# A change to a kernel

A Trainium2 kernel in raw Bass. Each change is traced through the code before it is run; then its result is given, and at the end why.

## The inputs

From the reference program:

~~~python
D_MODEL = 1024
BATCH = 1
SEQ = 512
DEPTH = 1
DEC_BATCH = 1
DEC_SEQ = 64
PAST_LEN = 256
CHUNK = 64
Q_BLOCK = 128
N_MEM = 256
FOX_HEADS = 8
FOX_HEAD_DIM = 64
FOX_WIDTH = FOX_HEADS * FOX_HEAD_DIM
MLA_HEADS = 8
MLA_NOPE_DIM = 64
MLA_ROPE_DIM = 32
MLA_V_DIM = 64
MLA_WIDTH = MLA_HEADS * MLA_V_DIM
MLA_Q_RANK = 384
MLA_KV_RANK = 256
MIX_WIDTH = FOX_WIDTH + MLA_WIDTH
MEM_HEADS = 4
MEM_HEAD_DIM = 128
MEM_WIDTH = MEM_HEADS * MEM_HEAD_DIM
D_FF = -(-8 * D_MODEL // (3 * 256)) * 256
ROPE_THETA = 10000.0
RMS_EPS = 1e-6
FORGET_BIAS_INIT = 3.0
FOX_SCALE = FOX_HEAD_DIM ** -0.5
MLA_SCALE = (MLA_NOPE_DIM + MLA_ROPE_DIM) ** -0.5
MEM_SCALE = MEM_HEAD_DIM ** -0.5
IN_SPLITS = (FOX_WIDTH, FOX_WIDTH, FOX_WIDTH, FOX_HEADS, MLA_Q_RANK, MLA_KV_RANK, MLA_ROPE_DIM)
IN_WIDTH = 3 * FOX_WIDTH + FOX_HEADS + MLA_Q_RANK + MLA_KV_RANK + MLA_ROPE_DIM
kernel_name = "hybrid_fox_mla_streaming_step"
~~~

The reference program's inputs, by name, type and shape:

~~~text
x_prompt: float32 [1, 512, 1024]
x_sample: float32 [1, 64, 1024]
mem_prompt: float32 [1, 256, 1024]
cache_fox_k: float32 [1, 1, 256, 8, 64]
cache_fox_v: float32 [1, 1, 256, 8, 64]
cache_fox_logf: float32 [1, 1, 256, 8]
cache_mla_ckv: float32 [1, 1, 256, 256]
cache_mla_kr: float32 [1, 1, 256, 32]
cache_mem_k: float32 [1, 1, 256, 4, 128]
cache_mem_v: float32 [1, 1, 256, 4, 128]
g_mix: float32 [1, 1024]
w_in: float32 [1, 1024, 2216]
b_f: float32 [1, 8]
g_cq: float32 [1, 384]
w_uq: float32 [1, 384, 768]
g_ckv: float32 [1, 256]
w_ukv: float32 [1, 256, 1024]
g_fox_out: float32 [1, 512]
g_mla_out: float32 [1, 512]
w_o: float32 [1, 1024, 1024]
g_mem_src: float32 [1, 1024]
w_mk: float32 [1, 1024, 512]
w_mv: float32 [1, 1024, 512]
g_mem: float32 [1, 1024]
w_mq: float32 [1, 1024, 512]
w_mo: float32 [1, 512, 1024]
g_ffn: float32 [1, 1024]
w_gate: float32 [1, 1024, 2816]
w_up: float32 [1, 1024, 2816]
w_down: float32 [1, 2816, 1024]
g_final: float32 [1024]
~~~

## The kernel

This version passes the check below. Parts that the changes do not touch are left out, as marked.

~~~python
from contextlib import ExitStack
import numpy as np
import concourse.bass as bass
from concourse import mybir
F32 = mybir.dt.float32
F32R = mybir.dt.float32r
BF16 = mybir.dt.bfloat16
ALU = mybir.AluOpType
ACT = mybir.ActivationFunctionType
AX = mybir.AxisListType.X
D = 1024
TP, TS = 512, 64
T = TP + TS
HT = T // 2
PAST = 256
NK = TP + PAST + TS
H, HD = 8, 64
QR, KVR, RD = 384, 256, 32
NM, MH, MD = 256, 4, 128
# ... lines 20 to 27 left out
MLA_SCALE = (HD + RD) ** -0.5
# ... lines 29 to 32 left out
IN_W = 3 * H * HD + H + QR + KVR + RD
# ... lines 34 to 39 left out
B_UQ = B_TAIL + 8
B_UKV = B_UQ + 4
B_WO = B_UKV + 2
B_MKV = B_WO + 8
# ... lines 44 to 51 left out
C_COS = C_ROPE + T
# ... lines 53 to 56 left out
def build(nc, i_, o_, cum_dram):
    end = nc.sbuf_usable_end
    cursor = (nc.sbuf_base + 63) // 64 * 64
    def place(name, shape, dt, at):
        size = int(np.prod(shape[1:])) * (2 if dt == BF16 else 4)
        assert at + size <= end, (name, at, size, end)
        return nc.alloc_sbuf_tensor_at(name, list(shape), dt, offset=at), at + (size + 63) // 64 * 64
    xT, cursor = place("xT", [128, KT, T], F32, cursor)
# ... lines 65 to 68 left out
    rstd, cursor = place("rstd", [128, T], F32, cursor)
# ... lines 70 to 72 left out
    sqacc, cursor = place("sqacc", [128, T], F32, cursor)
    ones, cursor = place("ones", [128, 128], F32, cursor)
    tmp2, cursor = place("tmp2", [128, 2, T], F32, cursor)
    hbase = cursor
    hhi, cursor = place("hhi", [128, KT, T], F32R, hbase)
    hlo, cursor = place("hlo", [128, KT, T], F32R, cursor)
    vbase = cursor
    hidhi, c = place("hidhi", [128, FT, T], F32R, vbase)
    hidlo, c = place("hidlo", [128, FT, T], F32R, c)
    yg, c = place("yg", [128, KT, T], F32, hbase)
    yout, c = place("yout", [128, 2, D], F32, c)
    qraw, c = place("qraw", [128, 4, T], F32, vbase)
    kraw, c = place("kraw", [128, 4, NK], F32, c)
# ... lines 86 to 92 left out
    cqT, c = place("cqT", [128, 3, T], F32, bslot)
    ckvT, c = place("ckvT", [128, 2, NK], F32, c)
# ... lines 95 to 97 left out
    ncum, _ = place("ncum", [8, NK], F32, c)
    probs, c = place("probs", [128, 5, 512], F32, c)
    krT, c = place("krT", [128, NK], F32, c)
    oT, cend = place("oT", [128, 8, T], F32, c)
# ... lines 102 to 107 left out
    ckr, c2 = place("ckr", [128, 2, RD], F32, c2)
    ropt, c2 = place("ropt", [128, 160], F32, c2)
    assert c2 <= cend
    maskb, c = place("maskb", [128, 2, 128], BF16, cend)
    identb, c = place("identb", [128, 128], BF16, c)
    rope, c = place("rope", [128, T], F32, c)
# ... lines 114 to 125 stand in the diff
    vm, c = place("vm", [128, 7, H * HD], F32, c)
# ... lines 127 to 135 stand in the diff
    qmh, c1 = place("qmh", [128, 2, T], F32R, vbase)
    qml, c1 = place("qml", [128, 2, T], F32R, c1)
    kmh, c1 = place("kmh", [128, 2, 512], F32R, c1)
    kml, c1 = place("kml", [128, 2, 512], F32R, c1)
    vmh, c1 = place("vmh", [128, 2, 4, 128], F32R, c1)
    vml, c1 = place("vml", [128, 2, 4, 128], F32R, c1)
# ... lines 142 to 145 left out
    mqT, c = place("mqT", [128, MH, T], F32, c)
# ... lines 147 to 149 left out
    assert c <= end
    mohi, c = place("mohi", [128, MH, T], F32R, hbase)
    molo, c = place("molo", [128, MH, T], F32R, c)
    with ExitStack() as ctx:
# ... lines 154 to 160 left out
        def two(pair):
            return ps[:, 2 * pair:2 * pair + 2, 0:HT]
# ... lines 163 to 168 left out
        w_used = sem("w_used")
# ... lines 170 to 172 left out
        s_sq, s_acc, s_ms = sem("s_sq"), sem("s_acc"), sem("s_ms")
        s_std, s_rstd = sem("s_std"), sem("s_rstd")
        s_ev = sem("s_ev")
# ... lines 176 to 181 left out
        s_tc, s_tcev = sem("s_tc"), sem("s_tcev")
        s_krl = sem("s_krl")
        s_zero, s_vz, s_out = sem("s_zero"), sem("s_vz"), sem("s_out")
        s_chi, s_clo = sem("s_chi"), sem("s_clo")
        s_qcp, s_qr = sem("s_qcp"), sem("s_qr")
        s_vmev, s_qrope = sem("s_vmev"), sem("s_qrope")
        s_krp = sem("s_krp")
# ... lines 189 to 195 left out
        def dmas(b):
            return 7 if B_UQ <= b < B_UKV else 4 if B_UKV <= b < B_WO else 1
        def loaded(b):
            return 16 * sum(dmas(x) for x in range(b % RAWS, b + 1, RAWS))
        NORMS = dict(mix=8, fox=4, mla=4, mem=8, ffn=8, fin=8)
        sq0, acc0, nth = {}, {}, {}
        for k, name in enumerate(NORMS):
            before = list(NORMS.values())[:k]
            nth[name], sq0[name], acc0[name] = k, sum(before), sum(before) + k
        E_QK, E_UQ, E_UKV, E_WO, E_MQ, E_MO, E_DOWN = 0, 8, 16, 20, 28, 32, 40
# ... lines 206 to 210 left out
        class Attn:
            def __init__(self, name, heads):
                self.name, self.heads = name, heads
                self.mem = name == "mem"
                self.prep_a, self.prep_p = sem(f"{name}_prep_a"), sem(f"{name}_prep_p")
                self.prep_va, self.prep_vp = sem(f"{name}_prep_va"), sem(f"{name}_prep_vp")
                self.pv0 = sem(f"{name}_pv0")
                self.qk = sem(f"{name}_qk")
# ... lines 219 to 222 left out
                self.pv, self.oc, self.o = sem(f"{name}_pv"), sem(f"{name}_oc"), sem(f"{name}_o")
                if name == "fox":
# ... lines 225 to 227 left out
                if self.mem:
                    self.pthi_t, self.ptlo_t, self.q, self.k, self.v = mpth, mptl, mqT, mkT, memv
                self.p = mprobs if self.mem else probs
                self.sfree = self.mx if name == "fox" else self.ex
            def cols(self, u):
                if self.mem:
# ... lines 234 to 242 left out
            def blocks(self, u):
                return 2 if self.mem else (u + 1 if u < 4 else 3)
# ... lines 245 to 247 left out
            def kept(self, t, u):
                n = self.blocks(u)
                if self.mem:
# ... lines 251 to 257 left out
        FOX, MLA, MEM = Attn("fox", H), Attn("mla", H), Attn("mem", MH)
        def need(eng, s, value, i=0, per=0):
            if isinstance(i, int):
                if value + per * i > 0:
                    eng.wait_ge(s, value + per * i)
            else:
                eng.wait_ge(s, i * per + value)
        small_loads = [
# ... lines 266 to 273 left out
            (rope[:, :], i_["consts"][:, C_ROPE:C_ROPE + T]),
# ... lines 275 to 290 left out
        def _(pe):
# ... lines 292 to 296 left out
            def a_block(b, kn, k0, xh, xl, pair, first, last, wait_k=None, weights=None):
                for k in range(kn):
                    if wait_k is not None:
                        pe.wait_ge(s_hlo, wait_k + k + 1)
                    for half in range(2):
                        cols = slice(half * HT, half * HT + HT)
                        w = (weights or (lambda lo, k: wv(b, lo, kn, 128)[:, k, :]))
                        mm = product(ps[:, 2 * pair + half, 0:HT], b, ((w(0, k), w(1, k)),
                                     (xh[:, k0 + k, cols], xl[:, k0 + k, cols])),
                                     first and k == 0, last and k == kn - 1)
                return mm
            def mean_square(name):
                pe.wait_ge(s_acc, acc0[name] + 1 + NORMS[name])
                for half in range(2):
                    mm = nc.tensor.matmul(ps[:, 6 + half, 0:HT], ones[:, :], sqacc[:, half * HT:half * HT + HT],
                                          start=True, stop=True)
                mm.then_inc(s_ms, 1)
# ... lines 314 to 322 left out
            def qk_body(i, first):
                for c in range(4):
                    b = B_QK + c
                    need(pe, w_lo, b + 1, i, 4)
                    need(pe, s_ev, E_QK + c - 1, i, 4)
                    a_block(b, KT, 0, hhi, hlo, c % 2, True, True,
                            N_MIX if first and c == 0 else None).then_inc(w_used, 1)
            pe.wait_ge(s_x, KT)
            mean_square("mix")
# ... lines 332 to 334 left out
            pe.wait_ge(s_rstd, nth["mix"] + 1)
# ... lines 336 to 339 left out
            def b_block(b, kn, k0, width, banks, xh, xl, cols, first, last):
                for k in range(kn):
                    for tt, bank in enumerate(banks):
                        a, n = cols(tt)
                        mm = product(ps[0:n, bank, 0:width], b,
                                     ((xh[:, k0 + k, a:a + n], xl[:, k0 + k, a:a + n]),
                                      (wv(b, 0, kn, width)[:, k, :], wv(b, 1, kn, width)[:, k, :])),
                                     first and k == 0, last and k == kn - 1)
                return mm
            tokens = lambda tt: (128 * tt, tok(tt))
            pe.wait_ge(s_ev, E_QK + 8)
            for c in range(4):
                pe.wait_ge(w_lo, B_V + c + 1)
                b_block(B_V + c, 2, 2 * c, 512, range(TT), hhi, hlo, tokens, c == 0, c == 3).then_inc(w_used, 1)
# ... lines 354 to 360 left out
            for g in range(2):
                pe.wait_ge(s_vev, TT) if g == 0 else pe.wait_ge(s_tail, TT)
                for c in range(4):
                    b = B_TAIL + 4 * g + c
                    pe.wait_ge(w_lo, b + 1)
                    b_block(b, 2, 2 * c, TG, range(TT), hhi, hlo, tokens, c == 0, c == 3).then_inc(w_used, 1)
# ... lines 367 to 385 left out
            for j in range(3):
                at = 1024 * ((j + 1) % 2)
                if j >= 1:
                    pe.wait_ge(s_tcev, j)
# ... lines 390 to 394 left out
            for j in range(3):
                at = 1024 * (j % 2)
                pe.wait_ge(s_tcev, 3 + j)
                c0, w = (H + QR + 128 * j, 128) if j < 2 else (H + QR + KVR, RD)
# ... lines 399 to 403 left out
                nc.tensor.transpose(flat[0:w, at + TP + PAST:at + NK], nat[0:TS, 4, c0:c0 + w],
                                    ident[0:TS, 0:TS]).then_inc(s_tc, 1)
            def attention(A):
                h_all = A.heads
                def scores(i, s):
                    u, c = s % 5, s // 5
                    if u == 0:
                        need(pe, A.prep_a, c + 1, i, 2)
# ... lines 412 to 414 left out
                    q = slice(128 * u, 128 * u + nq)
                    if A.mem:
                        ks = slice(0, 256) if u < 4 else slice(256, 512)
                        qt, kt = (qmh[:, c, q], qml[:, c, q]), (kmh[:, c, ks], kml[:, c, ks])
                        product(out, None, (qt, kt), True, True).then_inc(A.qk, 1)
                        return
                    ks = slice(0, A.cols(u)) if u < 4 else slice(TP, NK)
                    qt, kt = (qh[:, c, q], ql[:, c, q]), (kh[:, c, ks], kl[:, c, ks])
                    masked = A.name == "fox" or u < 4
                    mm = product(out, None, (qt, kt), True, not masked)
                    if masked:
                        n = nq
                        m = maskb[:, 0 if A.name == "fox" else 1, 0:n]
                        mm = nc.tensor.matmul(out[:, A.cols(u) - n:A.cols(u)], identb[:, 0:n], m, start=False, stop=True)
                    mm.then_inc(A.qk, 1)
                def turn(i, s):
# ... lines 431 to 433 left out
                    n = A.rows(u) if A.mem else 128
# ... lines 435 to 438 left out
                def values(i, c):
                    need(pe, A.ptlo, 5 * c + 5, i, 10)
                    need(pe, A.prep_va, c + 1, i, 2)
# ... lines 442 to 444 left out
                    for kb in range(2 if A.mem else 4):
                        for lo in range(2):
                            t = A.ptlo_t if lo else A.pthi_t
                            if A.mem:
                                rhs, out = t[:, 512 * kb:512 * kb + 512], ps[:, 5, 0:512]
                                mm = nc.tensor.matmul(out, vmh[:, hc, kb, :], rhs, start=(kb == 0 and lo == 0), stop=(kb == 1 and lo == 1))
                                if lo == 0:
                                    nc.tensor.matmul(out, vml[:, hc, kb, :], rhs, start=False, stop=False)
                            else:
                                rhs, out = t[:, 512 * kb:512 * kb + 512 - 128 * kb], ps[:, 5, 128 * kb:512]
                                mm = nc.tensor.matmul(out, vh[:, hc, kb, :], rhs, start=(kb == 0 and lo == 0), stop=(kb == 3 and lo == 1))
                        if kb == (1 if A.mem else 0):
                            mm.then_inc(A.pv0, 1)
                    n = 2 if A.mem else 3
                    at = 1024 if A.mem else 13 * 128
                    for kb in range(n):
                        for lo in range(2):
                            t = A.ptlo_t if lo else A.pthi_t
                            rhs, out = t[:, at + TS * kb:at + TS * kb + TS], ps[:, 6, 0:TS]
                            v = vmh[:, hc, 2 + kb, :] if A.mem else vh[:, hc, 4 + kb, :]
                            mm = nc.tensor.matmul(out, v, rhs, start=(kb == 0 and lo == 0), stop=(kb == n - 1 and lo == 1))
                            if A.mem and lo == 0:
                                nc.tensor.matmul(out, vml[:, hc, 2 + kb, :], rhs, start=False, stop=False)
                    mm.then_inc(A.pv, 1)
                def pair(i, first):
                    for s in range(10):
                        scores(i, s)
                        if not (first and s < 3):
                            turn(i, s - 3)
                        if s % 5 == 4 and not (first and s == 4):
                            values(i, s // 5 - 1)
                pair(0, True)
                if h_all // 2 > 2:
                    with pe.Fori(1, h_all // 2 - 1) as i:
                        pair(i, False)
                pair(h_all // 2 - 1, False)
                turn(h_all // 2, -3)
                turn(h_all // 2, -2)
                turn(h_all // 2, -1)
# ... lines 484 to 490 stand in the diff
                for c in range(2):
                    n = uq_n + c
                    if n >= 2:
                        pe.wait_ge(s_ev, E_UQ + n - 1)
                    if n == 0:
                        pe.wait_ge(s_clo, 5)
                    mm = a_block(B_UQ + j, 3, 0, cqhi, cqlo, n % 2, True, True,
                                 weights=lambda lo, k: wv(B_UQ + j, lo, 3, 256)[:, k, 128 * c:128 * c + 128])
                    if c == 0:
# ... lines 500 to 505 stand in the diff
                for q in range(2):
                    n = 2 * g + q
                    pe.wait_ge(s_ev, E_UKV + n - 1)
                    for half in range(2):
                        cols = slice(416 * half, 416 * half + 416)
                        for k in range(2):
                            w = [wv(b, lo, 2, 512)[:, k, 128 * q:128 * q + 128] for lo in range(2)]
                            mm = product(ps[:, 2 * (n % 2) + half, 0:416], b, (w, (ckvhi[:, k, cols], ckvlo[:, k, cols])),
                                         k == 0, k == 1)
                    mm.then_inc(s_qr, 1)
                for t in range(7):
                    m = 7 * g + t
# ... lines 518 to 523 stand in the diff
                                     ((ckvhi[:, k, 128 * t:128 * t + rows], ckvlo[:, k, 128 * t:128 * t + rows]), w),
                                     k == 0, k == 1)
                    mm.then_inc(w_used if t == 6 else s_mt, 1)
            pe.wait_ge(s_ev, E_UKV + 4)
            pe.wait_ge(s_vmev, 14)
            attention(MLA)
            mean_square("mla")
            def a_loop(base, e0, n0, xh, xl, kn, iters):
                def body(i, first):
                    for c in range(4):
                        need(pe, w_lo, base + c + 1, i, 4)
                        need(pe, s_ev, e0 + c - 1, i, 4)
                        a_block(base + c, kn, 0, xh, xl, c % 2, True, True,
                                n0 if first and c == 0 else None).then_inc(w_used, 1)
# ... lines 538 to 541 left out
            a_loop(B_WO, E_WO, N_OUT, hhi, hlo, KT, 2)
            for kt in range(KT):
                if kt == 0:
                    pe.wait_ge(s_memin, 16 * 3)
                    pe.wait_ge(s_ev, E_WO + 8)
# ... lines 547 to 551 left out
            mean_square("mem")
            for w in range(2):
                for c in range(4):
# ... lines 555 to 558 left out
                    elif c == 0:
                        pe.wait_ge(s_std, nth["mem"] + 1)
                    b_block(b, 2, 2 * c, 512, (4 + 2 * w, 5 + 2 * w), memT_h, memT_l, tokens, c == 0, c == 3)\
                        .then_inc(w_used, 1)
# ... lines 563 to 570 left out
            pe.wait_ge(s_ev, E_MQ + 4)
            attention(MEM)
            pe.wait_ge(MEM.o, MH)
            a_loop(B_MO, E_MO, None, mohi, molo, 4, 2)
            pe.wait_ge(s_ev, E_MO + 8)
            mean_square("ffn")
            def ffn(i, first):
                for c in range(4):
# ... lines 579 to 581 left out
                    else:
                        need(pe, s_hf, c // 2 - 1, i, 2)
                        if first and c == 3:
                            pe.wait_ge(s_std, nth["ffn"] + 1)
                    a_block(B_FF + c, KT, 0, hhi, hlo, c, True, True,
                            N_FFN if first and c == 0 else None).then_inc(w_used, 1)
# ... lines 588 to 592 left out
            def down(i, c2):
                k0 = 0
                for c, kn in enumerate(DOWN_K):
                    need(pe, w_lo, B_DOWN + 4 * c2 + c + 1, i, 8)
                    if c == 0:
                        need(pe, s_ev, E_DOWN + c2 - 1, i, 2)
                    a_block(B_DOWN + c, kn, k0, hidhi, hidlo, c2, c == 0, c == 3).then_inc(w_used, 1)
# ... lines 600 to 603 left out
            mean_square("fin")
            for tt in range(TT):
                if tt >= 2:
                    pe.wait_ge(s_yev, tt - 1)
                elif tt == 0:
                    pe.wait_ge(s_yg, KT)
                    pe.wait_ge(s_ev, E_DOWN + 8)
# ... lines 611 to 615 left out
                if tt == 0:
                    pe.wait_ge(s_rstd, nth["fin"] + 1)
# ... lines 618 to 622 left out
        def _(act):
            copy = ACT.Copy
            def split(c, i=0, per=0):
                act.wait_ge(w_load[c % RAWS], loaded(c) + i * (16 * per // RAWS) if per else loaded(c))
                need(act, w_used, c - SLOTS + 1, i, per)
                nc.scalar.activation(whi[:, c % SLOTS, :], wraw[:, c % RAWS, :], copy).then_inc(w_hi, 1)
# ... lines 629 to 632 left out
            def square(name, j, src, i=0, per=0):
                need(act, s_acc, acc0[name] + j, i, per)
                nc.scalar.activation(tmp2[:, j % 2, :], src, ACT.Square).then_inc(s_sq, 1)
            def std(name, n):
                act.wait_ge(s_ms, nth[name] + 1)
                act.wait_ge(s_const, 1)
                nc.scalar.activation(halves(rstd[:, :]), two(3), ACT.Sqrt, bias=small[:, S_EPS:S_EPS + 1],
                                     scale=1.0 / n).then_inc(s_std, 1)
# ... lines 641 to 646 stand in the diff
            act.wait_ge(s_acc, 1)
            for j in range(KT):
                act.wait_ge(s_tx, j + 1)
                nc.scalar.activation(xT[:, j, :], flat[:, 1024 * (j % 2):1024 * (j % 2) + T], copy).then_inc(s_x, 1)
                act.wait_ge(s_x, j + 1)
# ... lines 652 to 655 left out
            std("mix", D)
# ... lines 657 to 659 left out
            for tt in range(TT):
# ... lines 661 to 664 left out
                nc.scalar.activation(kout[0:n, tt % 2, :], ps[0:n, 5 + tt % 2, :], copy).then_inc(s_kout, 1)
# ... lines 666 to 679 left out
            act.wait_ge(s_std, 1)
# ... lines 681 to 692 left out
            nc.scalar.activation(ncum[:, 0:TP], ps[0:8, 5, :], copy, scale=-1.0)
            nc.scalar.activation(ncum[:, TP:NK], ps[0:8, 6, 0:NK - TP], copy, scale=-1.0).then_inc(s_ncum, 1)
            act.wait_ge(s_ncum, 1)
            act.dma_start(cum_dram, ncum[:, :]).then_inc(s_cumd, 16)
            act.wait_ge(s_logf, 1)
            lf = ropt[:, 120:160].rearrange("p (t h) -> p t h", h=H)
            with nc.allow_non_contiguous_dma(reason="rows of 8"):
                store(o_["p_fox_logf"].rearrange("(t p) n -> p t n", p=128), lf[:, 0:4, :])
                store(o_["s_fox_logf"], lf[0:TS, 4, :])
# ... lines 702 to 707 stand in the diff
                nc.scalar.activation(cqT[:, j, :], flat[:, at:at + T], copy, scale=gains[:, G_CQ + j:G_CQ + j + 1])\
                    .then_inc(s_tcev, 1)
            for j in range(3):
                act.wait_ge(s_tc, 5 + j)
                at = 1024 * (j % 2)
                if j < 2:
                    nc.scalar.activation(ckvT[:, j, :], flat[:, at:at + NK], copy).then_inc(s_tcev, 1)
                else:
                    nc.scalar.activation(krT[0:RD, :], flat[0:RD, at:at + NK], copy)
                    nc.scalar.activation(krT[64:64 + RD, :], flat[0:RD, at:at + NK], copy).then_inc(s_tcev, 1)
            store(o_["p_mla_ckv"].rearrange("(t p) n -> p t n", p=128), nat[:, 0:4, H + QR:H + QR + KVR])
# ... lines 719 to 747 stand in the diff
                    need(act, A.mx, s + 1, i, 10)
                    if A.name != "fox":
                        need(act, A.tr, s - 4, i, 10)
                    src = A.p[0:n, u, 0:w] if A.name == "fox" else A.score(s)
                    nc.scalar.activation(A.p[0:n, u, 0:w], src, ACT.Exp, bias=small[0:n, S_NMAX + u:S_NMAX + u + 1],
                                         scale=-1.0 if A.name == "fox" else 1.0,
                                         accum_out=small[0:n, S_SUM + u:S_SUM + u + 1]).then_inc(A.ex, 1)
                def turned_hi(i, s):
# ... lines 756 to 759 left out
                    if u == 1:
                        need(act, A.pv, c, i, 2)
                    nc.scalar.activation(A.kept(A.pthi_t, u), A.turned(s), copy).then_inc(A.pthi, 1)
                def out(i, c):
                    need(act, A.pv, c + 1, i, 2)
                    if A.mem:
                        nc.scalar.activation(mohi[:, 2 * i + c, :], flat[:, 5 * 512:5 * 512 + T], copy).then_inc(A.oc, 1)
                        return
                    need(act, A.o, c, i, 2)
                    nc.scalar.activation(osum[:, :], flat[64:128, 5 * 512:5 * 512 + T], copy).then_inc(A.oc, 1)
                def pair(i, first, last):
                    for s in range(10):
                        if s % 5 == 4:
                            expo(i, s)
                        if not (first and s < 4):
                            turned_hi(i, s - 4)
# ... lines 776 to 789 stand in the diff
                        pair(i, False, False)
                pair(np_ - 1, False, True)
                turned_hi(np_, -4)
                out(np_, -2)
                for s in (-3, -2, -1):
                    turned_hi(np_, s)
# ... lines 796 to 819 stand in the diff
                    rows = 128 if t < 6 else TS
# ... lines 821 to 834 stand in the diff
                square("mla", j, oT[:, 4 + j, :])
            std("mla", 512)
            act.dma_start(memn[:, :, :], i_["mem_prompt"].rearrange("(t p) n -> p t n", p=128)).then_inc(s_memin, 16)
            act.dma_start(memk[:, 2:4, :], i_["cache_mem_k"].rearrange("(t p) n -> p t n", p=128)).then_inc(s_memin, 16)
            act.dma_start(memv[:, 2:4, :], i_["cache_mem_v"].rearrange("(t p) n -> p t n", p=128)).then_inc(s_memin, 16)
            act.wait_ge(w_used, B_UKV + 2)
            for j in range(KT):
                act.wait_ge(s_onorm, j + 1)
                nc.scalar.activation(hhi[:, j, :], oT[:, j, :], copy).then_inc(s_hhi, 1)
            def update(name, base, iters, squares=True):
                act.wait_ge(s_acc, acc0[name] + 1)
                with act.Fori(0, iters) as i:
                    for c in range(4):
                        need(act, s_ev, {"mem": E_WO, "ffn": E_MO}[name] + c + 1, i, 4)
                        need(act, s_acc, acc0[name] + c, i, 4)
# ... lines 850 to 852 left out
            act.wait_ge(s_acc, acc0["mla"] + 5)
# ... lines 854 to 860 left out
            update("mem", B_WO, 2)
            act.wait_ge(s_kt, TT + KT)
            for kt in range(KT):
# ... lines 864 to 866 left out
                nc.scalar.activation(memT_h[:, kt, :], flat[:, at:at + NM], copy, scale=gains[:, G_SRC + kt:G_SRC + kt + 1])\
                    .then_inc(s_mth, 1)
            std("mem", D)
            act.wait_ge(w_used, B_WO + 8)
# ... lines 871 to 876 left out
            for m in range(MH):
                act.wait_ge(s_mkt, m + 1)
                nc.scalar.activation(mkT[:, m, :], ps[:, m, :], copy).then_inc(s_mktev, 1)
            for c in range(4):
                split(B_MQ + 4 + c)
            act.wait_ge(s_ev, E_MQ + 4)
            act.wait_ge(s_mktev, MH)
            attention(MEM)
# ... lines 885 to 887 left out
            std("ffn", D)
            act.wait_ge(s_out, 16 * N_OUT_ALL)
            assert outs[0] == N_OUT_ALL
            with act.Fori(0, FT // 2) as i:
                for f in range(2):
# ... lines 893 to 896 left out
                    nc.scalar.activation(hidhi[:, 2 * i + f, :], tmp2[:, 1, :], copy).then_inc(s_hidhi, 1)
                    split(B_FF + 5 + 2 * f, i, 4)
            act.wait_ge(s_acc, acc0["fin"] + 1)
            act.wait_ge(w_used, B_DOWN)
            def final_tile(i):
                nc.scalar.activation(yg[:, i, :], xT[:, i, :], copy, scale=gains[:, bass.ds(i + G_FIN, 1)])\
                    .then_inc(s_yg, 1)
            with act.Fori(0, 7) as i:
                for c in range(4):
                    split(B_DOWN + 4 + c, i, 4)
                need(act, s_ev, E_DOWN + 1, i, 1)
                need(act, s_acc, acc0["fin"] + 1, i, 1)
                nc.scalar.activation(tmp2[:, 0, :], xT[:, i, :], ACT.Square).then_inc(s_sq, 1)
                final_tile(i)
            act.wait_ge(s_ev, E_DOWN + 8)
            act.wait_ge(s_acc, acc0["fin"] + 8)
            nc.scalar.activation(tmp2[:, 0, :], xT[:, 7, :], ACT.Square).then_inc(s_sq, 1)
            final_tile(7)
            std("fin", D)
            act.wait_ge(s_rcol, 2)
            for tt in range(TT):
# ... lines 918 to 921 left out
                nc.scalar.activation(yout[0:n, tt % 2, :], flat[0:n, 1024 * (tt % 2):1024 * (tt % 2) + D], copy,
# ... lines 923 to 925 left out
        def _(dve):
# ... lines 927 to 929 left out
            def start_norm(name):
                need(dve, s_ms, nth[name])
                v.memset(sqacc[:, :], 0.0).then_inc(s_acc, 1)
            def accumulate(name, j, i=0, per=0, slot=None):
                need(dve, s_sq, sq0[name] + j + 1, i, per)
                need(dve, s_acc, acc0[name] + 1 + j, i, per)
                v.tensor_tensor(sqacc[:, :], sqacc[:, :], tmp2[:, j % 2 if slot is None else slot, :], ALU.add)\
                    .then_inc(s_acc, 1)
            def reciprocal_std(name):
                dve.wait_ge(s_std, nth[name] + 1)
                v.reciprocal(rstd[:, :], rstd[:, :]).then_inc(s_rstd, 1)
                dve.wait_ge(s_rstd, nth[name] + 1)
# ... lines 942 to 949 left out
            for j in range(KT):
                operand_lo(j, N_MIX, G_MIX)
                accumulate("mix", j)
            reciprocal_std("mix")
            for j in range(8):
                dve.wait_ge(w_used, B_QK + j + 1)
                if j < 4:
                    v.scalar_tensor_tensor(halves(qraw[:, j, :]), two(j % 2), FOX_SCALE, halves(rstd[:, :]),
                                           ALU.mult, ALU.mult).then_inc(s_ev, 1)
                else:
                    b, rest = 2 * (j % 2), TP - HT
                    v.tensor_tensor(kraw[:, j - 4, 0:HT], ps[:, b, 0:HT], rstd[:, 0:HT], ALU.mult)
                    v.tensor_tensor(kraw[:, j - 4, HT:TP], ps[:, b + 1, 0:rest], rstd[:, HT:TP], ALU.mult)
                    v.tensor_tensor(kraw[:, j - 4, TP + PAST:NK], ps[:, b + 1, rest:HT], rstd[:, TP:T], ALU.mult)\
                        .then_inc(s_ev, 1)
# ... lines 965 to 972 left out
            v.memset(vraw[64:128, 6, :], 0.0).then_inc(s_vz, 1)
            dve.wait_ge(w_used, B_V + 4)
# ... lines 975 to 977 left out
            for g in range(2):
                dve.wait_ge(w_used, B_TAIL + 4 * g + 4)
# ... lines 980 to 1019 left out
            v.memset(probs[0:TS, 4, 320:384], 0.0).then_inc(s_vz, 1)
            def attention(A):
                def maxima(i, s):
                    u, c = s % 5, s // 5
                    n, w = A.rows(u), A.cols(u)
                    need(dve, A.qk, s + 1, i, 10)
                    nmax = small[0:n, S_NMAX + u:S_NMAX + u + 1]
                    if A.name == "fox":
# ... lines 1028 to 1033 left out
                        v.tensor_tensor_reduce(A.p[0:n, u, 0:w], A.score(s), nck[0:n, c, at:at + w], -1.0, BIG,
# ... lines 1035 to 1052 left out
                def out(i, c):
                    need(dve, A.oc, c + 1, i, 2)
                    o = flat[:, 5 * 512:5 * 512 + T]
                    if A.mem:
# ... lines 1057 to 1059 left out
                    v.tensor_tensor(oT[64 * p:64 * p + 64, A.o0 + (i - 1 if c < 0 else i), :], o[0:64], osum[:, :], ALU.add)\
                        .then_inc(A.o, 1)
                def pair(i, first):
                    for s in range(10):
                        if not (first and s < 5):
                            turned_lo(i, s - 5)
# ... lines 1066 to 1072 stand in the diff
                if np_ > 2:
                    with dve.Fori(1, np_ - 1) as i:
                        pair(i, False)
                pair(np_ - 1, False)
                normalise(np_, -1)
                out(np_, -2)
# ... lines 1079 to 1082 left out
            def group_norm(name, o0):
                start_norm(name)
                for j in range(4):
                    accumulate(name, j)
                reciprocal_std(name)
                for j in range(4):
                    v.scalar_tensor_tensor(oT[:, o0 + j, :], oT[:, o0 + j, :], gains[:, G_OUT + o0 + j:G_OUT + o0 + j + 1],
                                           rstd[:, :], ALU.mult, ALU.mult).then_inc(s_onorm, 1)
# ... lines 1091 to 1104 stand in the diff
                a, b = slice(r0, r0 + 32), slice(r0 + 32, r0 + 64)
                pr = two(n % 2)
                v.tensor_tensor(halves(tmp2[a, 1, :]), pr[b], halves(rope[b, :]), ALU.mult)
                v.tensor_tensor(halves(qm[a, n, :]), pr[a], halves(rope[a, :]), ALU.mult).then_inc(s_ev, 1)
                dve.wait_ge(s_ev, E_UQ + n + 1)
                v.tensor_tensor(qm[a, n, :], qm[a, n, :], tmp2[a, 1, :], ALU.add).then_inc(s_qrope, 1)
            v.memset(vm[64:128, 6, :], 0.0).then_inc(s_vz, 1)
            for n in range(4):
                dve.wait_ge(s_qr, 4 + n + 1)
                b = 2 * (n % 2)
                v.tensor_copy(km[:, n, :].rearrange("p (a b) -> p a b", a=2), ps[:, b:b + 2, 0:416]).then_inc(s_ev, 1)
            reciprocal_std("fox")
# ... lines 1117 to 1119 left out
            attention(MLA)
# ... lines 1121 to 1124 left out
            def update(name, base):
                start_norm(name)
                with dve.Fori(0, 2) as i:
                    for c in range(4):
                        need(dve, w_used, base + c + 1, i, 4)
                        x = xT[:, 4 * i + c, :]
                        v.tensor_tensor(halves(x), two(c % 2), halves(x), ALU.add).then_inc(s_ev, 1)
                        accumulate(name, c, i, 4)
            update("mem", B_WO)
# ... lines 1134 to 1142 left out
            reciprocal_std("mem")
            dve.wait_ge(s_mrstd, 1)
            for w, t_ in enumerate((memk, memv)):
                dve.wait_ge(w_used, B_MKV + 4 * w + 4)
                for t in range(2):
                    v.tensor_scalar(t_[:, t, :], ps[:, 4 + 2 * w + t, :], rcol[:, 5 + t:6 + t], None, ALU.mult).then_inc(s_mkv, 1)
            for j in range(4):
                dve.wait_ge(w_used, B_MQ + j + 1)
                v.scalar_tensor_tensor(halves(mqT[:, j, :]), two(j % 2), MEM_SCALE, halves(rstd[:, :]), ALU.mult, ALU.mult)\
                    .then_inc(s_ev, 1)
            attention(MEM)
# ... lines 1154 to 1158 left out
            with dve.Fori(0, FT // 2) as i:
                for t in range(2):
                    need(dve, w_used, B_FF + 2 * t + 1, i, 4)
                    v.tensor_tensor(halves(tmp2[:, 0, :]), two(2 * t), halves(rstd[:, :]), ALU.mult).then_inc(s_gr, 1)
                    need(dve, w_used, B_FF + 2 * t + 2, i, 4)
# ... lines 1164 to 1173 left out
            def last_update(i, c):
                need(dve, w_used, B_DOWN + 4 * c + 4, i, 8)
                x = xT[:, 2 * i + c, :]
                v.tensor_tensor(halves(x), two(c), halves(x), ALU.add).then_inc(s_ev, 1)
                accumulate("fin", c, i, 2, slot=0)
# ... lines 1179 to 1184 left out
        def _(pool):
            g = nc.gpsimd
            def rest(c, i=0, per=0):
                need(pool, w_hi, c + 1, i, per)
                g.tensor_tensor(wlo[:, c % SLOTS, :], wraw[:, c % RAWS, :], whi[:, c % SLOTS, :].bitcast(F32),
                                ALU.subtract).then_inc(w_lo, 1)
            def rests(first, count):
                with pool.Fori(0, count // 4) as i:
                    for c in range(4):
                        rest(first + c, i, 4)
            def preps(A):
                def prep(i, p):
                    r = slice(64 * p, 64 * p + 64)
                    head = 2 * i + p
                    if A.mem:
                        q, k = (qml[:, p, :], A.q[:, head, :], qmh[:, p, :]), (kml[:, p, :], A.k[:, head, :], kmh[:, p, :])
                        vl, vv, vhi = vml[:, p, :, :], A.v[:, :, bass.ts(head, 128)], vmh[:, p, :, :]
                    else:
                        rq = r if A.name == "fox" else slice(0, 128)
                        q = (ql[rq, p, :], A.q[rq, i if A.name == "fox" else head, :], qh[rq, p, :])
                        k = (kl[r, p, :], A.k[r, i, :], kh[r, p, :])
                        vl, vv, vhi = vh[:, p, :, 64:128], A.v[:, :, bass.ts(head, 64)], vh[:, p, :, 0:64]
                    need(pool, A.prep_vp, p, i, 2)
                    need(pool, A.prep_a, p + 1, i, 2)
                    g.tensor_tensor(q[0], q[1], q[2].bitcast(F32), ALU.subtract).then_inc(A.prep_p, 1)
                    need(pool, A.prep_p, 2 * p + 1, i, 4)
                    g.tensor_tensor(k[0], k[1], k[2].bitcast(F32), ALU.subtract).then_inc(A.prep_p, 1)
                    need(pool, A.prep_p, 2 * p + 2, i, 4)
                    need(pool, A.prep_va, p + 1, i, 2)
                    g.tensor_tensor(vl, vv, vhi.bitcast(F32), ALU.subtract).then_inc(A.prep_vp, 1)
                for p in range(2):
                    prep(0, p)
                with pool.Fori(1, A.heads // 2) as i:
                    for p in range(2):
                        prep(i, p)
            rests(0, B_UKV)
            pool.wait_ge(w_used, B_UQ)
# ... lines 1222 to 1230 stand in the diff
            g.tensor_tensor(kl[64:64 + RD, 0, :], krT[64:64 + RD, :], kh[64:64 + RD, 0, :].bitcast(F32), ALU.subtract)\
                .then_inc(s_krl, 1)
            pool.wait_ge(s_krl, 1)
            g.tensor_tensor(kl[0:RD, 1, :], krT[0:RD, :], kh[0:RD, 1, :].bitcast(F32), ALU.subtract)\
# ... lines 1235 to 1240 stand in the diff
        @block.sync
        def _(sp):
            def slot(c, k=None, n=None):
                r = wraw[:, c % RAWS, 0:k * n]
                return r.rearrange("p (k n) -> p k n", k=k)
            def load(c, src, i=0, per=0):
# ... lines 1247 to 1254 left out
            def columns(w, first, last, base):
                for i0 in ([0] if first == 0 else []):
                    for c in range(4):
                        load(base + c, w[:, 128 * c:128 * c + 128])
                with sp.Fori(max(first, 1), last) as i:
                    for c in range(4):
                        load(base + c, w[:, bass.ds(512 * i + 128 * c, 128)], i, 4)
# ... lines 1262 to 1278 left out
            sp.wait_ge(w_used, B_UQ)
            for c in range(2):
                sp.dma_start(nck[:, c, :], cum_dram[c:c + 1, :].to_broadcast([128, NK])).then_inc(s_nck[c], 16)
            with sp.Fori(1, H // 2) as i:
                for c in range(2):
                    need(sp, FOX.mx, 5 * c - 5, i, 10)
                    sp.dma_start(nck[:, c, :], cum_dram[bass.ds(2 * i + c, 1), :].to_broadcast([128, NK]))\
                        .then_inc(s_nck[c], 16)
            for g in range(2):
                b = B_UKV + g
# ... lines 1289 to 1294 left out
            columns(i_["w_o"], 0, 2, B_WO)
# ... lines 1296 to 1300 left out
            with sp.Fori(0, FT // 2) as i:
                for c in range(4):
                    load(B_FF + c, i_["w_up" if c % 2 else "w_gate"][:, bass.ds(256 * i + 128 * (c // 2), 128)], i, 4)
            with sp.Fori(0, KT) as i:
                k0 = 0
                for c, kn in enumerate(DOWN_K):
                    load(B_DOWN + c, i_["w_down"][128 * k0:128 * (k0 + kn), bass.ds(128 * i, 128)], i, 4)
# ... lines 1308 to 1315 left out
def constants():
# ... lines 1317 to 1323 left out
    half = RD // 2
# ... lines 1325 to 1329 left out
    for r0 in (0, 64):
        c[r0:r0 + 32, C_ROPE:C_ROPE + T] = np.concatenate([cos, cos], 1).T * sc
        c[r0 + 32:r0 + 64, C_ROPE:C_ROPE + T] = np.concatenate([-sin, sin], 1).T * sc
# ... lines 1333 to 1337 left out
def kernel(x_prompt, x_sample, mem_prompt, cache_fox_k, cache_fox_v, cache_fox_logf, cache_mla_ckv, cache_mla_kr,
# ... lines 1339 to 1354 left out
    outs = dict(y_prompt=(TP, D), y_sample=(TS, D), p_fox_k=(TP, 512), p_fox_v=(TP, 512), p_fox_logf=(TP, H),
                p_mla_ckv=(TP, KVR), p_mla_kr=(TP, RD), p_mem_k=(NM, 512), p_mem_v=(NM, 512), s_fox_k=(TS, 512),
                s_fox_v=(TS, 512), s_fox_logf=(TS, H), s_mla_ckv=(TS, KVR), s_mla_kr=(TS, RD))
# ... lines 1358 to 1360 left out
    cum = nc.dram_tensor("gate_sums", (H, NK), F32, kind="Internal").ap()
# ... lines 1362 to 1372 left out
~~~

## The check

Each version is built for the chip and then run in the instruction-level simulator with its race detector on. The run must end, and the outputs must be finite and agree with the reference within bounds. A version can fail by a data race, a semaphore race, a deadlock, NaN or inf, wrong values, a read of memory that it has not written, or a refusal by the build. The simulator fills memory that was never written with NaN and refuses most reads of bytes that still belong to an earlier tile. The race detector takes semaphore waits and drains, with what follows from them, as order. Queue order serves between TensorE's matmuls and transposes, except in the row-tile case below; on another engine it does not order a compute instruction's write after an earlier compute instruction's read, whatever the distance. It also counts as data races, when nothing orders them, two engines on one PSUM bank and 32-partition quadrant, reads included; two matmuls from different row tiles of one tiling mode into one bank and quadrant; and two Pool instructions in which different Q7 cores both read or both write the same 16 partitions, the cores being counted from each operand's start partition. A wait on an engine's compute instruction covers its earlier compute instructions. Most reads of SBUF or PSUM bytes last written under another tensor's name are refused, padding included.

## Change 1, to the kernel above

~~~diff
--- before.py
+++ after.py
@@ -114,12 +114,14 @@
     osum, c = place("osum", [64, T], F32, c)
     maskf, c = place("maskf", [128, 2, 128], F32, c)
     kout, _ = place("kout", [128, 2, H * HD], F32, bslot + 13696)
-    qh, c = place("qh", [128, 2, T], F32R, hbase)
+    kh, c = place("kh", [128, 2, NK], F32R, hbase)
+    kl, c = place("kl", [128, 2, NK], F32R, c)
+    ckv_base = hbase + 2 * 3 * T * 4
+    assert c <= ckv_base
+    vh, c = place("vh", [128, 2, 7, 128], F32R, ckv_base)
+    nck, c = place("nck", [128, 2, NK], F32, c)
+    qh, c = place("qh", [128, 2, T], F32R, c)
     ql, c = place("ql", [128, 2, T], F32R, c)
-    kh, c = place("kh", [128, 2, NK], F32R, c)
-    kl, c = place("kl", [128, 2, NK], F32R, c)
-    vh, c = place("vh", [128, 2, 7, 128], F32R, c)
-    nck, c = place("nck", [128, 2, NK], F32, c)
     assert c <= vbase
     qm, c = place("qm", [128, H, T], F32, vbase)
     km, c = place("km", [128, 4, NK], F32, c)
@@ -127,9 +129,10 @@
     assert c <= bslot
     cqhi, c = place("cqhi", [128, 3, T], F32R, hbase)
     cqlo, c = place("cqlo", [128, 3, T], F32R, c)
+    assert c == ckv_base
     ckvhi, c = place("ckvhi", [128, 2, NK], F32R, c)
     ckvlo, c = place("ckvlo", [128, 2, NK], F32R, c)
-    assert c <= vbase
+    assert c <= ckv_base + 2 * 7 * 128 * 4 + 2 * NK * 4
     memT_h, c = place("memT_h", [128, KT, NM], F32R, vbase)
     memT_l, c = place("memT_l", [128, KT, NM], F32R, c)
     memn, c = place("memn", [128, 2, D], F32, c)
@@ -484,7 +487,6 @@
                 values(h_all // 2, -1)
             pe.wait_ge(s_tcev, 7)
             attention(FOX)
-            mean_square("fox")
             for j in range(4):
                 pe.wait_ge(w_lo, B_UQ + j + 1)
                 uq_n = 2 * j
@@ -500,6 +502,7 @@
                         mm.then_inc(s_qr, 1)
                     else:
                         mm.then_inc(w_used, 1)
+            mean_square("fox")
             for g in range(2):
                 b = B_UKV + g
                 pe.wait_ge(w_lo, b + 1)
@@ -518,6 +521,8 @@
                     rows = 128 if t < 6 else TS
                     if m >= 4:
                         pe.wait_ge(s_vmev, m - 3)
+                    elif m == 2:
+                        pe.wait_ge(s_std, nth["fox"] + 1)
                     for k in range(2):
                         w = [wv(b, lo, 2, 512)[:, k, 256:512] for lo in range(2)]
                         mm = product(ps[0:rows, 4 + m % 4, 0:256], b,
@@ -641,6 +646,31 @@
             def operand(j, n0, src, gain):
                 nc.scalar.activation(hhi[:, j, :], src[:, j, :], copy, scale=gains[:, gain + j:gain + j + 1])\
                     .then_inc(s_hhi, 1)
+            def prep(A, i, c, parts="qk"):
+                p = c % 2
+                need(act, A.qk, 5 * c - 5, i, 10)
+                pair = i + c // 2
+                head = 2 * i + c
+                r = slice(64 * p, 64 * p + 64)
+                if "q" in parts:
+                    if A.mem:
+                        nc.scalar.activation(qmh[:, p, :], A.q[:, head, :], copy)
+                    elif A.name == "fox":
+                        nc.scalar.activation(qh[r, p, :], A.q[r, pair, :], copy)
+                    else:
+                        nc.scalar.activation(qh[:, p, :], A.q[:, head, :], copy)
+                if "k" in parts:
+                    if A.mem:
+                        nc.scalar.activation(kmh[:, p, :], A.k[:, head, :], copy).then_inc(A.prep_a, 1)
+                    else:
+                        nc.scalar.activation(kh[r, p, :], A.k[r, pair, :], copy).then_inc(A.prep_a, 1)
+            def prep_v(A, i, c):
+                p, head = c % 2, 2 * i + c
+                need(act, A.pv, c - 1, i, 2)
+                if A.mem:
+                    nc.scalar.activation(vmh[:, p, :, :], A.v[:, :, bass.ts(head, 128)], copy).then_inc(A.prep_va, 1)
+                else:
+                    nc.scalar.activation(vh[:, p, :, 0:64], A.v[:, :, bass.ts(head, 64)], copy).then_inc(A.prep_va, 1)
             for n, (dst, src) in enumerate(small_loads):
                 act.dma_start(dst, src).then_inc(s_in2, 16)
             act.wait_ge(s_in, 16 * N_IN)
@@ -702,6 +732,11 @@
             act.wait_ge(s_tc, 1)
             nc.scalar.activation(kraw[:, :, TP:TP + PAST], flat[:, 0:1024].rearrange("p (h n) -> p h n", h=4), copy)\
                 .then_inc(s_tcev, 1)
+            act.wait_ge(s_zero, 4)
+            act.wait_ge(s_vz, 1)
+            act.wait_ge(s_tcev, 1)
+            prep(FOX, 0, 0)
+            prep_v(FOX, 0, 0)
             for j in range(3):
                 act.wait_ge(s_tc, 2 + j)
                 at = 1024 * ((j + 1) % 2)
@@ -719,29 +754,7 @@
             store(o_["s_mla_ckv"], nat[0:TS, 4, H + QR:H + QR + KVR])
             store(o_["p_mla_kr"].rearrange("(t p) n -> p t n", p=128), nat[:, 0:4, H + QR + KVR:TAIL_W])
             store(o_["s_mla_kr"], nat[0:TS, 4, H + QR + KVR:TAIL_W])
-            def attention(A):
-                def prep(i, c):
-                    p = c % 2
-                    need(act, A.qk, 5 * c - 5, i, 10)
-                    pair = i + c // 2
-                    head = 2 * i + c
-                    r = slice(64 * p, 64 * p + 64)
-                    if A.mem:
-                        nc.scalar.activation(qmh[:, p, :], A.q[:, head, :], copy)
-                        nc.scalar.activation(kmh[:, p, :], A.k[:, head, :], copy).then_inc(A.prep_a, 1)
-                        return
-                    if A.name == "fox":
-                        nc.scalar.activation(qh[r, p, :], A.q[r, pair, :], copy)
-                    else:
-                        nc.scalar.activation(qh[:, p, :], A.q[:, head, :], copy)
-                    nc.scalar.activation(kh[r, p, :], A.k[r, pair, :], copy).then_inc(A.prep_a, 1)
-                def prep_v(i, c):
-                    p, head = c % 2, 2 * i + c
-                    need(act, A.pv, c - 1, i, 2)
-                    if A.mem:
-                        nc.scalar.activation(vmh[:, p, :, :], A.v[:, :, bass.ts(head, 128)], copy).then_inc(A.prep_va, 1)
-                    else:
-                        nc.scalar.activation(vh[:, p, :, 0:64], A.v[:, :, bass.ts(head, 64)], copy).then_inc(A.prep_va, 1)
+            def attention(A, prepared=False):
                 def expo(i, s):
                     u = s % 5
                     n, w = A.rows(u), A.cols(u)
@@ -776,14 +789,17 @@
                         if s % 5 < 4:
                             expo(i, s)
                         if s % 5 == 0 and not (last and s == 5):
-                            prep(i, s // 5 + 1)
-                        if s % 5 == 1 and not first:
+                            prep(A, i, s // 5 + 1, "q")
+                        if s % 5 == 1 and not (last and s == 6):
+                            prep(A, i, s // 5 + 1, "k")
+                        if s % 5 == 2 and not first:
                             out(i, s // 5 - 2)
-                        if s % 5 == 2 and not (first and s == 2):
-                            prep_v(i, s // 5)
+                        if s % 5 == 3 and not (first and s == 3):
+                            prep_v(A, i, s // 5)
                 np_ = A.heads // 2
-                prep(0, 0)
-                prep_v(0, 0)
+                if not prepared:
+                    prep(A, 0, 0)
+                    prep_v(A, 0, 0)
                 pair(0, True, False)
                 if np_ > 2:
                     with act.Fori(1, np_ - 1) as i:
@@ -796,24 +812,23 @@
                 out(np_, -1)
             act.wait_ge(s_out, 16 * N_OUT_NAT)
             assert outs[0] == N_OUT_NAT
-            act.wait_ge(s_zero, 4)
             act.wait_ge(s_vz, 2)
-            attention(FOX)
+            attention(FOX, prepared=True)
+            for j in range(3):
+                nc.scalar.activation(cqhi[:, j, :], cqT[:, j, :], copy).then_inc(s_chi, 1)
+            for j in range(2):
+                nc.scalar.activation(ckvhi[:, j, :], ckvT[:, j, :], copy).then_inc(s_chi, 1)
             act.wait_ge(s_acc, acc0["fox"] + 1)
             act.wait_ge(FOX.o, H)
             for j in range(4):
                 square("fox", j, oT[:, j, :])
-            std("fox", 512)
-            for j in range(3):
-                nc.scalar.activation(cqhi[:, j, :], cqT[:, j, :], copy).then_inc(s_chi, 1)
-            for j in range(2):
-                nc.scalar.activation(ckvhi[:, j, :], ckvT[:, j, :], copy).then_inc(s_chi, 1)
             for j in range(4):
                 for c in range(2):
                     n = 2 * j + c
                     act.wait_ge(s_qr, j + 1) if c == 0 else act.wait_ge(w_used, B_UQ + j + 1)
                     nc.scalar.activation(halves(qm[:, n, :]), two(n % 2), copy, scale=MLA_SCALE).then_inc(s_qcp, 1)
                 split(B_UQ + 4 + j)
+            std("fox", 512)
             for g in range(2):
                 for t in range(7):
                     act.wait_ge(s_mt, 6 * g + t + 1) if t < 6 else act.wait_ge(w_used, B_UKV + g + 1)
@@ -821,14 +836,19 @@
                     nc.scalar.activation(vm[0:rows, t, 256 * g:256 * g + 256], ps[0:rows, 4 + (7 * g + t) % 4, 0:256], copy)\
                         .then_inc(s_vmev, 1)
                 split(B_UKV + 4 + g)
-            act.wait_ge(s_zero, 6)
+                if g == 0:
+                    act.wait_ge(s_zero, 6)
+                    nc.scalar.activation(kh[64:64 + RD, 0, :], krT[64:64 + RD, :], copy)
+                    nc.scalar.activation(kh[0:RD, 1, :], krT[0:RD, :], copy).then_inc(s_krp, 1)
+                    act.wait_ge(s_qrope, 1)
+                    act.wait_ge(s_ev, E_UKV + 1)
+                    prep(MLA, 0, 0)
             act.wait_ge(s_vz, 3)
-            nc.scalar.activation(kh[64:64 + RD, 0, :], krT[64:64 + RD, :], copy)
-            nc.scalar.activation(kh[0:RD, 1, :], krT[0:RD, :], copy).then_inc(s_krp, 1)
             act.wait_ge(s_qrope, H)
             act.wait_ge(s_ev, E_UKV + 4)
             act.wait_ge(s_vmev, 14)
-            attention(MLA)
+            prep_v(MLA, 0, 0)
+            attention(MLA, prepared=True)
             act.wait_ge(s_acc, acc0["mla"] + 1)
             act.wait_ge(MLA.o, H)
             for j in range(4):
@@ -1066,7 +1086,7 @@
                         maxima(i, s)
                         if not (first and s < 1):
                             normalise(i, s - 1)
-                        if s % 5 == 1 and not first:
+                        if s % 5 == 2 and not first:
                             out(i, s // 5 - 2)
                 np_ = A.heads // 2
                 pair(0, True)
@@ -1091,14 +1111,14 @@
             dve.wait_ge(s_out, 16 * N_OUT_NAT)
             attention(FOX)
             start_norm("fox")
-            for j in range(4):
-                accumulate("fox", j)
             for j in range(3):
                 dve.wait_ge(s_chi, j + 1)
                 v.tensor_tensor(cqlo[:, j, :], cqT[:, j, :], f(cqhi[:, j, :]), ALU.subtract).then_inc(s_clo, 1)
             for j in range(2):
                 dve.wait_ge(s_chi, 3 + j + 1)
                 v.tensor_tensor(ckvlo[:, j, :], ckvT[:, j, :], f(ckvhi[:, j, :]), ALU.subtract).then_inc(s_clo, 1)
+            for j in range(4):
+                accumulate("fox", j)
             for n in range(8):
                 dve.wait_ge(s_qcp, n + 1)
                 r0 = 64 if n % 2 == 0 else 0
@@ -1222,9 +1242,9 @@
             for t in (qh, ql, kh, kl):
                 g.memset(t[:, :, :].bitcast(F32), 0.0).then_inc(s_zero, 1)
             preps(FOX)
-            for b in range(B_UKV, B_WO + 4):
+            for b in range(B_UKV, B_WO + 2):
                 rest(b)
-            pool.wait_ge(w_used, B_WO)
+            pool.wait_ge(w_used, B_UKV)
             for t in (kh, kl):
                 g.memset(t[:, :, :].bitcast(F32), 0.0).then_inc(s_zero, 1)
             pool.wait_ge(s_krp, 1)
@@ -1235,6 +1255,8 @@
                 .then_inc(s_krl, 1)
             pool.wait_ge(s_krl, 2)
             preps(MLA)
+            rest(B_WO + 2)
+            rest(B_WO + 3)
             rests(B_WO + 4, B_MO + 4 - (B_WO + 4))
             preps(MEM)
             rests(B_MO + 4, B_END - (B_MO + 4))
~~~

### Trace

1. Hunks in order.
- Layout: kh, kl, vh, nck, qh, ql are reordered over the h region, with `ckv_base` at hbase + 13824.
- Asserts: cqhi/cqlo must end at `ckv_base`, and ckvhi/ckvlo must end by the end of nck.
- PE: `mean_square("fox")` (banks 6, 7) moves from before the UQ blocks to after them.
- PE: at m == 2 a wait on s_std is added.
- ACT: `prep` and `prep_v` become outer functions, split into parts q and k.
- ACT: `prep(FOX, 0, 0)` and `prep_v(FOX, 0, 0)` move before the cq transposes' evictions, behind s_zero 4, s_vz 1 and s_tcev 1.
- ACT pair: q at u = 0, k at u = 1, out at u = 2, prep_v at u = 3.
- ACT after FOX: cqhi/ckvhi copies come first, then the squares, the qm copies, then `std("fox", 512)`.
- ACT in UKV: the krT copies and `prep(MLA, 0, 0)` come after g = 0, and prep_v after the loop.
- DVE: out moves to u = 2; the cqlo/ckvlo subtractions come before the four `accumulate("fox", j)`.
- Pool: rests stop at B_WO + 2, the memsets wait w_used B_UKV, and two rests follow preps(MLA).

2. Layout in bytes from hbase. kh takes 0..6656 and kl ends at 13312, under 13824. vh is 7168 bytes, to 20992; nck 6656, to 27648; qh 4608, to 32256; ql ends at 36864. The h region is 2 × 8 × 576 × 4 = 36864, so `c <= vbase` holds exactly. cqhi and cqlo take 6912 each, ending at 13824. ckvhi ends at 20480 and ckvlo at 27136, under 27648. The asserts hold, and qh/ql now lie clear of every cq/ckv tensor.

3. May the early FOX prep write kh and qh while PE still reads hhi? ACT waits `s_zero` 4, and Pool issues those memsets after `pool.wait_ge(w_used, B_UQ)`, which ends the last h matmul. Pool first needs w_hi for all blocks up to B_UKV; no split stands between the new wait and the old one, so the same splits are already issued. No cycle arises there.

4. Are the sources of that prep written? kraw's cached columns are ACT's own, covered by `act.wait_ge(s_tcev, 1)`. qraw and the other kraw columns reach ACT through s_tc: PE waited `s_ev, E_QK + 8` before the V blocks. DVE's vraw tiles come through `pe.wait_ge(s_vev, TT)` and s_tc, and the memset rows through s_vz 1. The wait for the cached vraw DMA is in omitted lines and stays unjudged.

5. After FOX, may ACT write cqhi over kh/kl and ckvhi over vh? Its last `out(np_, -1)` needs A.pv at 8, which PE gives after its last values; those follow all scores. DVE writes ckvlo over nck and the end of vh after s_chi, which ACT raises after waiting A.mx for every score, so DVE's nck reads are covered as well.

6. Does the moved mean square deadlock or collide? PE runs UQ with s_clo 5; DVE gives that before accumulating. ACT's squares need s_acc up to acc0 + 3, which DVE supplies without needing UQ. PE then waits acc0 + 5 and writes banks 6, 7. In UKV, t = 0 and 1 use banks 4 and 5; m = 2 would use bank 6 and waits `s_std`, which ACT posts after its qm copies. The order is acyclic and the banks are kept apart.

7. DVE neighbours of the moved accumulates. The new order is: subtractions, `accumulate("fox", 0..3)`, then the rope loop. With j = 3, accumulate reads `tmp2[:, j % 2, :]`, that is tmp2[:, 1, :], having waited s_sq for square 3 and s_acc for acc0 + 4; the latter covers accumulate 2 only. Its own completion raises s_acc to acc0 + 5.
The rope loop at n = 0 then has `dve.wait_ge(s_qcp, 1)`, r0 = 64, and writes `halves(tmp2[a, 1, :])`, partitions 64..95 of the same slot. Is accumulate 3's read ordered before that write?

8. Follow s_qcp 1 backward. ACT increments it on the qm copy, after `act.wait_ge(s_qr, 1)` and after square 3. Square 3 waited s_acc acc0 + 3, which is accumulate 1. s_qr 1 comes from PE, whose first UQ block waited s_clo 5, signalled by the DVE subtractions standing before the accumulates. PE's wait on acc0 + 5 now sits after all the UQ blocks. Nothing on either path includes accumulate 3.
In the old order std("fox") came before the qm copies and waited s_ms, and PE's mean_square waited acc0 + 5; that chain is what ordered this pair, and the move removes it.

9. Could DVE queue order or a later wait serve? The check states that outside TensorE queue order does not put a compute instruction's write after an earlier compute instruction's read. The loop's `dve.wait_ge(s_ev, E_UQ + n + 1)` follows the tmp2 write at n = 0, so it is too late. From n = 1 the s_ev wait of the previous trip covers the accumulate, and at n = 2 or 7 the slot's previous reader is covered by the s_ev wait of the trip before. The unordered pair is thus accumulate 3 against the n = 0 write, with no hidden line between them.

10. Remaining places. Pool's kh/kl memset waits w_used B_UKV, the last UQ block, so the cqhi/cqlo reads are finished. Its rests reach B_WO + 1, and ACT's UQ loop splits B_UKV..B_UKV + 3 = B_WO + 1, so Pool is not starved. `prep(MLA, 0, 0)` has s_qrope 1 for qm head 0, E_UKV + 1 for km pair 0 and s_zero 6 for kh. `prep_v(MLA, 0, 0)` writes vh over ckvhi after s_vmev 14, when PE has ended its ckv reads. In the pairs, the q copy at u = 0 and the k copy at u = 1 both keep the A.qk wait, and prep_a follows the k copy. These close as far as printed.

11. Weighing: space, banks and progress hold. The one fault is structural and present on every schedule: the DVE write of tmp2[64:96, 1, :] has no semaphore path from accumulate 3's read of tmp2[:, 1, :]. The forecast is that the race detector reports a write-after-read data race on tmp2 right after FOX attention.

Verdict before the run: it fails with a data race (chance of passing: 6 in 100).

### Result

The version failed with a data race.

~~~text
RaceCondition: Single-core race (core 0)
WRITE(tmp2_60) without proper synchronization with prior op READ(tmp2_60) which is DVE instruction #318, but this WRITE is only synchronized with DVE instructions through #317.
Prior Instruction I-6230 : DVE TensorTensor wait:S[s_acc]>=13 out=[dt.float32@sqacc_58_set:[[576, 128], [1, 576]]] in=[dt.float32@sqacc_58_set:[[576, 128], [1, 576]], dt.float32@tmp2_60_set+576:[[1152, 128], [1, 576]]] op=AluOpType.add  update:S[s_acc]++1
Current Instruction I-6232 : DVE TensorTensor wait:S[s_qcp]>=1 out=[dt.float32@tmp2_60_set+74304:[[1152, 32], [1, 576]]] in=[dt.float32@ps_set+393216:[[4096, 32], [512, 2], [1, 288]], dt.float32@rope_92_set+55296:[[576, 32], [1, 576]]] op=AluOpType.mult 
~~~

## Trying a fix

Steps 7 to 9 found this: I-6230 is accumulate 3 (`s_acc` 13, reading tmp2 slot 1 at +576), and I-6232 is the n = 0 write at +74304, partition 64 of that slot. Before that write DVE must wait for `acc0["fox"] + 5`, which is 14.

~~~diff
--- before.py
+++ after.py
@@ -1120,4 +1120,5 @@
             for j in range(4):
                 accumulate("fox", j)
+            dve.wait_ge(s_acc, acc0["fox"] + 5)
             for n in range(8):
                 dve.wait_ge(s_qcp, n + 1)
~~~

Accumulate 3 itself raises `s_acc` from 13 to 14, so the wait covers its read and every earlier DVE instruction. Square 3 needs only `s_acc` 12 and no rope work, so no cycle arises; later trips inherit the order. The moved work and the early MLA prep keep their waits as printed. The main risk is a second fault hidden behind this one in the reordered attention or in left-out lines. Chance of passing: 87 in 100.

The patched version passed the check.

The run confirms that the single wait closes the reported race and that the rest of the change passes with it; the patched version was not run on a chip. The patch cures the fault with a real completion edge. It keeps all of the change and gives up only any overlap between accumulate 3 and the first rope write. No other printed place needs the same wait. The other moves were not tested one by one.

## Why change 1 failed

The rule that decides the case comes with the check: outside TensorE, queue order does not put a compute instruction's write after an earlier compute instruction's read, so the reuse of a `tmp2` slot needs a path of completion waits, direct or through other engines, or a drain. Before the change, `std("fox", 512)` stood ahead of the qm copies and, through `s_ms`, carried PE's wait for all four accumulates to the rope loop. A second path stood beside it: the accumulates came before the subtractions, so PE's `s_clo` 5 wait ahead of the first UQ block covered them too and reached the rope loop through `s_qr` and `s_qcp`. The change removed both, by moving the mean square and `std` behind the UQ work and the accumulates behind the subtractions.

A chip run is not shown. By the model of held instructions on the Trainium skill's VectorE page, the rope write starts only after earlier Vector work has finished, since its output starts in quadrant 2 and the previous output `sqacc` in quadrant 0. On that model only the checker objects.

The trace in hindsight. The forecast was right, and by the real cause. The deciding steps 7 and 9 hold, and so does step 8 on the new order: they name the pair, follow `s_qcp` back through both paths, and rule out queue order and the later `s_ev` wait. The last sentence of step 8 is wrong in naming the `std` chain as what ordered the pair before: in the old order `s_clo` 5 ordered it as well.

Step 4 left the cached vraw load open because its wait is in omitted lines. The patched version keeps all the moves of the change and passes, so the simulator met no fault there, nor in the layout, bank and deadlock questions of steps 2 to 6 and 10.

To carry over. When a reduction step is moved past the evictions that used to wait for it, recheck each scratch slot it reads: the last reader of `tmp2` must be ordered by a completion wait, direct or through other engines, or by a drain, before the next same-engine write, because each chain that supplied that order may have moved away.
